# A change to a kernel

A Trainium2 kernel in raw Bass. Each change is traced through the code before it is run; then its result is given, and at the end why.

## The inputs

From the reference program:

~~~python
D_MODEL = 1024
BATCH = 1
SEQ = 1024
DEPTH = 1
CTX_LEN = 256
GRID_W = 64
GDN_HEADS = 4
GDN_DK = 128
GDN_DV = 128
GDN_CONV = 5
GDN_CHUNK = 64
DIFF_HEADS = 4
DIFF_DK = 64
DIFF_DV = 2 * DIFF_DK
Q_BLOCK = 128
ROPE_THETA = 10000.0
D_MIX = GDN_HEADS * GDN_DV + DIFF_HEADS * DIFF_DV
GDN_QK = GDN_HEADS * GDN_DK
GDN_QKV = 2 * GDN_QK + GDN_HEADS * GDN_DV
GDN_Z = GDN_HEADS * GDN_DV
GDN_GATES = 2 * GDN_HEADS
GDN_COLS = GDN_QKV + GDN_Z + 2 * GDN_GATES
DIFF_QK = DIFF_HEADS * 2 * DIFF_DK
DIFF_COLS = 2 * DIFF_QK + DIFF_HEADS * DIFF_DV
IN_COLS = GDN_COLS + DIFF_COLS
MOE_GROUPS = 4
EXPERTS_PER_GROUP = 8
N_EXPERTS = MOE_GROUPS * EXPERTS_PER_GROUP
TOPK_IN_GROUP = 2
D_EXPERT = 512
EXPERT_BLOCK = 128
LN_EPS = 1e-5
NORM_EPS = 1e-6
kernel_name = 'hybrid_gdn_diffattn_hmoe_block'
~~~

The reference program's inputs, by name, type and shape:

~~~text
x: float32 [1, 1024, 1024]
c: float32 [1, 1024]
ctx: float32 [1, 256, 1024]
c_ctx: float32 [1024]
w_ada: float32 [1, 1024, 6144]
b_ada: float32 [1, 6144]
w_in: float32 [1, 1024, 3600]
conv_w: float32 [1, 5, 1536]
gdn_a_log: float32 [1, 2, 4]
gdn_dt_bias: float32 [1, 2, 4]
gdn_norm_w: float32 [1, 128]
diff_lambda: float32 [1, 4, 64]
diff_norm_w: float32 [1, 128]
w_out: float32 [1, 1024, 1024]
ln1_g: float32 [1, 1024]
ln1_b: float32 [1, 1024]
w_router_group: float32 [1, 1024, 4]
b_router_group: float32 [1, 4]
w_router_expert: float32 [1, 1024, 32]
b_router_expert: float32 [1, 32]
w_expert_gate: float32 [1, 32, 1024, 512]
w_expert_up: float32 [1, 32, 1024, 512]
w_expert_down: float32 [1, 32, 512, 1024]
ln2_g: float32 [1, 1024]
ln2_b: float32 [1, 1024]
~~~

## The kernel

This version passes the check below. Parts that the changes do not touch are left out, as marked.

~~~python
import math
from contextlib import ExitStack, contextmanager
import numpy as np
import concourse.bass as bass
from concourse import mybir
F32 = mybir.dt.float32
I32 = mybir.dt.int32
F32R = mybir.dt.float32r
ALU = mybir.AluOpType
ACT = mybir.ActivationFunctionType
AX = mybir.AxisListType.X
P = 128
D = 1024
KD = D // P
SEQ, CTX = 1024, 256
TL, TC = SEQ // P, CTX // P
TT = TL + TC
TOK = SEQ + CTX
# ... lines 19 to 21 left out
NC = 512
CONV = 5
NMOD = 6 * D
NG, NE, EG = 4, 32, 8
DE = 512
SUB = 32
SUBS = P // SUB
QUADS = 2 * SEQ // P + NE // SUBS
BLOCKS = QUADS * SUBS
RANKS = BLOCKS + 4
PLAN_EXPERT, PLAN_QUADS, PLAN_EXPERTS, PLAN_BLOCKS = 0, NE, NE + 1, NE + 2
PLAN = PLAN_BLOCKS + 1
# ... lines 34 to 39 stand in the diff
LN_EPS, NORM_EPS = 1e-5, 1e-6
LAM_INIT = 0.8 - 0.6 * math.exp(0.0)
GDN_GATES_AT = 4 * HD
DIFF_AT = GDN_GATES_AT + 16
TAIL_AT = [DIFF_AT + HD, DIFF_AT, DIFF_AT + 2 * HD, 3 * HD]
BIG = 1.0e30
GATE_KINDS = 5
G_DECAY, G_NEGC, G_EGC, G_ETOT, G_TAIL = range(GATE_KINDS)
LEVELS32 = 5
class Link:
    def __init__(self, eng, sem):
        self.eng, self.sem, self.base, self.n = eng, sem, 0, 0
# ... lines 52 to 66 left out
class Machine:
    def __init__(self, nc, dram):
        self.nc, self.dram = nc, dram
        self.top, self.limit = 16512, 229312
        self.high = 229312 - 4 * (H * TOK + TT * HD + TT * 16)
        self.psum = nc.alloc_psum_tensor("psum", [P, 8 * NC], F32)
        self.keep = {}
    def sb(self, name, shape, dt=F32):
        size = 4 * int(np.prod(shape[1:]))
        t = self.nc.alloc_sbuf_tensor_at(name, shape, dt, offset=self.top)
        self.top += -(-size // 32) * 32
        assert self.top <= self.limit, f"{name} ends at {self.top}"
        return t
    def bank(self, b, n=NC, at=0):
        return self.psum[:, b * NC + at:b * NC + at + n]
    def sem(self, name, lasting=False):
        s = self.nc.alloc_semaphore(name)
        if not lasting:
            self.phase_sems.append(s)
        return s
    def scratch(self, name, shape, dt=F32):
        self.dram[name] = self.nc.dram_tensor(name, shape, dt, kind="Internal").ap()
        return self.dram[name]
def split_product(nc, out, x, w, first, final):
    for n, (a, b) in enumerate(((x[0], w[0]), (x[1], w[0]), (x[0], w[1]))):
        last = nc.tensor.matmul(out, a, b, start=(first and n == 0), stop=(final and n == 2))
    return last
def one(ap, i):
    return ap[bass.ds(i, 1)]
# ... lines 96 to 99 left out
def layer_norm_stats(nc, dve, link, st, mv, src, plain=False):
    for c in range(2):
        last = nc.vector.bn_stats(st[:, c, :], src[:, c * NC:(c + 1) * NC])
    link(last, plain=plain)
# ... lines 104 to 107 left out
class Modulation:
    def __init__(self, m, g, bank, ring, part):
        self.m, self.g, self.bank, self.ring, self.part = m, g, bank, ring, part
        self.loaded = [m.sem(f"ada_loaded{g}_{u}") for u in range(len(ring))]
        self.product, self.kept, self.turned, self.cols_kept = (
            m.sem(f"ada_{n}{g}") for n in ("product", "kept", "turned", "cols_kept"))
        self.w = m.dram["w_ada"].rearrange("(k p) (g n) -> g k p n", p=P, n=GW)
    def load(self, sp, k):
        u, n = k % len(self.ring), k // len(self.ring)
        if n:
            sp.wait_ge(self.product, k - len(self.ring) + 1)
        sp.dma_start(self.ring[u][:, :], self.w[self.g, k]).then_inc(self.loaded[u], 16)
    def multiply(self, pe, k):
        m, u, n = self.m, k % len(self.ring), k // len(self.ring)
        pe.wait_ge(self.loaded[u], 16 * n + 16)
# ... lines 123 to 130 left out
    def turn(self, pe, chunks, banks):
        m = self.m
        pe.wait_ge(self.kept, 1)
        for j in range(4):
            for c in chunks:
                at = 32 * c
                last = m.nc.tensor.matmul(m.bank(banks[c], 2, 2 * j), self.part[at:at + 32, j * P:(j + 1) * P],
                                          m.keep["ident"][at:at + 32, at:at + 2], start=True, stop=True, tile_position=(at, 0))
        last.then_inc(self.turned, 1)
    def keep_columns(self, dve, chunks, banks, first):
        m, modT = self.m, self.m.keep["modT"]
        dve.wait_ge(self.turned, 1)
        for n, c in enumerate(chunks):
            j = first + 4 * n
            last = m.nc.vector.tensor_copy(modT[:, j:j + 4, :], m.bank(banks[c], 8).rearrange("p (j r) -> p j r", r=2))
        last.then_inc(self.cols_kept, 1)
    def scale_columns(self, dve, scale):
        dve.wait_ge(self.cols_kept, 1)
        here = self.m.keep["modT"][:, scale * KD:(scale + 1) * KD, :]
        return self.m.nc.vector.tensor_scalar(here, here, 1.0, None, ALU.add)
def normed_input(m):
    nc, d = m.nc, m.dram
    mask = m.sb("mask", [P, 7, P])
    m.spare = {"masks": (m.top - 4 * 6 * P, m.top)}
    modT = m.sb("modT", [P, 5 * KD, 2])
# ... lines 156 to 158 left out
    m.keep.update(mask=mask, modT=modT, ident=mask[:, 0, :], ones=mask[:, 1, :], tri=[mask[:, 2, :], mask[:, 3, :]],
                  before=mask[:, 4, :], neg=[mask[:, 5, :], mask[:, 6, :]])
    m.keep.update(small=small, eps_ln=small[:, 68:69], eps_norm=small[:, 69:70])
    ident = m.keep["ident"]
    m.scratch("mod_rows", [6, D])
# ... lines 164 to 186 left out
    loaded = [m.sem(f"x_loaded{u}") for u in range(TT)]
# ... lines 188 to 199 left out
    with nc.Block() as block:
        @block.sync
        def _(sp):
            def load(t):
                sp.dma_start(xt[t][:, :], x[t]).then_inc(loaded[t], 16)
            load(0)
            sp.dma_start(craw[:, :, :], d["c_cols"].rearrange("p (k r) -> p k r", r=2)).then_inc(c_loaded, 16)
            sp.dma_start(small[:, :], d["small"]).then_inc(small_loaded, 16)
            load(1)
            sp.dma_start(mask[:, :, :], d["masks"].rearrange("p (s n) -> p s n", n=P)).then_inc(small_loaded, 16)
            for t in range(2, 7):
                load(t)
            for k in range(KD):
                if k < 3:
                    load(7 + k)
                ada.load(sp, k)
# ... lines 216 to 223 left out
        def _(act):
            def deviation(t):
                act.wait_ge(stats, t + 1)
                nc.scalar.activation(sd[t][:, :], mv[t][:, 1:2], ACT.Sqrt, bias=m.keep["eps_ln"]).then_inc(std, 1)
            def norm(t):
                act.wait_ge(shifted, t + 1)
                nc.scalar.activation(xt[t][:, :], xt[t][:, :], ACT.Identity, scale=sd[t][:, :], bias=nb[t][:, :]).then_inc(normed, 1)
# ... lines 231 to 233 left out
            def modulate(k, dst):
                for r, here in STREAMS:
                    last = nc.scalar.activation(dst[:, here], hT[:, k, here], ACT.Identity,
                                                scale=modT[:, KD + k, r:r + 1], bias=modT[:, k, r:r + 1])
# ... lines 238 to 256 left out
        def _(pe):
            def turn(t):
# ... lines 259 to 262 left out
                for k in range(KD):
                    last = nc.tensor.transpose(turned_x(t, k < LOW_K)[:, k % LOW_K, :], xt[t][:, k * P:(k + 1) * P], ident)
# ... lines 265 to 285 left out
        def _(dve):
            link = Link(dve, own)
            def measure(t):
                dve.wait_ge(loaded[t], 16)
# ... lines 290 to 298 left out
            def modulate(k):
                if k >= 2:
                    dve.wait_ge(rested, k - 1)
                for r, here in STREAMS:
                    last = nc.vector.tensor_scalar(h[k % 2][:, here], hT[:, k, here],
                                                   modT[:, KD + k, r:r + 1], modT[:, k, r:r + 1], ALU.mult, ALU.add)
# ... lines 305 to 323 left out
            for k in range(KD):
                if k in BY_ACT:
                    dve.wait_ge(by_act, BY_ACT.index(k) + 1)
                    src = made[k]
                else:
                    modulate(k)
                    src = h[k % 2]
                dve.wait_ge(headed, k + 1)
                nc.vector.tensor_tensor(hT_rest[:, k, :], src[:, :], hT_head[:, k, :], ALU.subtract).then_inc(rested, 1)
# ... lines 333 to 341 left out
def load_head(m, sp, c):
    if c == 0:
        sp.dma_start(m.keep["cw"][:, :], m.dram["conv_cols"]).then_inc(m.keep["cw_loaded"], 16)
    sp.dma_start(m.keep["wm"][c % 2][:, :, :], m.dram["w_in"][:, c * P:(c + 1) * P].rearrange("(k p) n -> p k n", p=P)
                 ).then_inc(m.keep["wm_loaded"][c % 2], 16)
def load_tail(m, sp, g):
    at, loaded = TAIL_AT[g], m.keep["wt_loaded"][g % 2]
    sp.dma_start(m.keep["wt"][g % 2][:, :, 0:NC], m.dram["w_in"][:, at:at + NC].rearrange("(k p) n -> p k n", p=P)).then_inc(loaded, 16)
    if TAIL_AT[g] == DIFF_AT + 2 * HD:
        gates = m.dram["w_in"][:, GDN_GATES_AT:DIFF_AT].rearrange("(k p) n -> p k n", p=P)
        sp.dma_start(m.keep["wt"][g % 2][:, :, NC:], gates).then_inc(loaded, 16)
# ... lines 353 to 355 left out
def delta_inputs(m):
    nc, d, ident, hT_head, hT_rest = (m.nc, m.dram, m.keep["ident"], m.keep["hT_head"], m.keep["hT_rest"])
# ... lines 358 to 378 left out
    raw = [m.sb(f"raw{u}", [P, TT, P]) for u in range(2)]
# ... lines 380 to 392 left out
    QK = 2 * H
# ... lines 394 to 399 left out
    with nc.Block() as block:
# ... lines 401 to 409 left out
        def _(pool):
# ... lines 411 to 414 left out
            for c in range(PARTS):
                u, h = c % 2, c % H
                if c >= H:
                    pool.wait_ge(normed if c < QK else kept, c + 1)
                    src = nrm[u] if c < QK else raw[u]
                    dst = d["k" if c < QK else "v"][:, :, h * P:(h + 1) * P].rearrange("t p n -> p t n")
                    pool.dma_start(dst, src[:, :, :]).then_inc(tok_stored[u], 16)
# ... lines 422 to 428 left out
        def _(pe):
# ... lines 430 to 439 left out
            def turn(c):
                pe.wait_ge(silued, c + 1)
                pe.wait_ge(kept, c)
                for t in range(tiles(c)):
                    at = t * P + (gap if t >= TL else 0)
                    last = nc.tensor.transpose(m.psum[:, 3 * NC + t * P:3 * NC + (t + 1) * P],
                                               act_out[c % 2][:, at:at + P], ident)
                last.then_inc(turned, 1)
            def turn_back(c):
                pe.wait_ge(normed, c + 1)
                for g, t0 in enumerate(range(0, tiles(c), 4)):
# ... lines 451 to 453 left out
                    for t in range(t0, min(t0 + 4, tiles(c))):
                        last = nc.tensor.transpose(m.bank(6 + n % 2, P, (t - t0) * P), nrm[c % 2][:, t, :], ident)
# ... lines 456 to 477 left out
        def _(act):
            for c in range(PARTS + 1):
# ... lines 480 to 485 left out
                if c < PARTS:
# ... lines 487 to 490 left out
                    if c >= H or c < 2:
                        src = m.psum[:, SEQ:TOK] if c >= H else hT_head[:, 0, SEQ:TOK]
                        nc.scalar.activation(padded[u][:, 2 * gap + SEQ:2 * gap + TOK], src, ACT.Copy)
# ... lines 494 to 509 left out
                if c:
# ... lines 511 to 517 left out
                    nc.scalar.activation(raw[u][:, 0:n, :], m.psum[:, 3 * NC:3 * NC + n * P].rearrange("p (t n) -> p t n", n=P),
                                         ACT.Copy).then_inc(kept, 1)
                    if b < QK:
                        act.wait_ge(summed, b + 1)
                        nc.scalar.activation(sd[:, :], ssq[:, :], ACT.Sqrt, bias=m.keep["eps_norm"]).then_inc(rooted, 1)
        @block.vector
        def _(dve):
# ... lines 525 to 534 left out
            for c in range(PARTS):
# ... lines 536 to 555 left out
                if 1 <= c <= QK:
# ... lines 557 to 563 left out
                    link(nc.vector.tensor_tensor(nrm[u][:, 0:n, :], raw[u][:, 0:n, :], raw[u][:, 0:n, :], ALU.mult))
# ... lines 565 to 573 left out
                    nc.vector.tensor_tensor(nrm[u][:, 0:n, :], raw[u][:, 0:n, :], sd[:, 0:n].unsqueeze(2).to_broadcast([P, n, P]),
                                            ALU.mult).then_inc(normed, 1)
    m.top = top
def token_inputs(m):
    nc, d, ident = m.nc, m.dram, m.keep["ident"]
# ... lines 579 to 602 left out
    g_loaded, g_own, folded, softened, gated, sums, rows_kept, rows_stored_, tailed, exped, exped_e, decayed = (
        m.sem("dg_" + n) for n in ("loaded", "own", "folded", "softened", "gated", "sums", "rows_kept", "rows_stored", "tailed", "exped",
                                   "exped_e", "decayed"))
    K, Q, V, Z = range(4)
    PREPARE = 3
    items = [(g, t) for g in range(4) for t in (FIRST_TILES if g == K else range(TT if g == V else TL))]
    ends = [sum(g <= e for g, _ in items) for e in range(4)]
    turning = ends[Q]
    small_loaded = m.sem("d_small_loaded")
    read, roped, turned, turned_kept = (m.sem("d_" + n) for n in ("read", "roped", "turned", "turned_kept"))
    proj, headed, split = (m.keep["d_" + n] for n in ("proj", "headed", "split"))
    kept, stored = m.sem("d_kept"), m.sem("d_stored")
    at = m.high + 4 * H * TOK
    wa = [nc.alloc_sbuf_tensor_at(f"wa_late{u}", [P, GW], F32, offset=at + 4 * GW * u) for u in range(2)]
    parts = [nc.alloc_sbuf_tensor_at("ada_part_late0", [P, PIECE], F32, offset=at + 4 * 2 * GW),
             nc.alloc_sbuf_tensor_at("ada_part_late1", [P, PIECE], F32, offset=at + 4 * (2 * GW + PIECE))]
    ada = [Modulation(m, g + 1, 3, wa, parts[g]) for g in range(2)]
    bias_loaded = [m.sem(f"ada_bias_loaded{g}") for g in range(2)]
    rows_stored, scaled = [m.sem(f"ada_rows_stored{g}") for g in range(2)], m.sem("ada_scaled")
    ADA_ITEMS = [[3, 3, 4, 5, 5, 6, 7, 8], [*range(10, 18)]]
    SHIFTS, SCALES = {2: 7, 3: 4}, {0: 5, 1: 6}
    own = m.sem("d_dve_link")
    stores = [(Q, t) for t in range(TL)] + [(Z, t) for t in range(TL)]
    def gate(k, r):
        return gates[:, :, :].rearrange("p t (k r h) -> p t k r h", k=2, r=2)[:, :, k, r, :]
    def span(g):
        return NC + 16 * (g == V)
    def right_bank(n):
        return m.bank((4, 7)[n % 2], NC + 16 - LEFT)
    def in_turn(before, item, after):
        for n, (g, t) in enumerate(items):
            if n == PREPARE + (ends[g - 1] if g else 0) and g + 1 < 4:
                before(g + 1)
            item(n, g, t)
            if 0 <= n - 2 < turning:
                after(n - 2, *items[n - 2])
    with nc.Block() as block:
        @block.sync
        def _(sp):
            sp.dma_start(rope[:, :, :, :], d["rope"].rearrange("(t p) (f n) -> p t f n", p=P, f=2)).then_inc(small_loaded, 16)
            sp.dma_start(rg[:, :, :, :], d["rep_gates"].rearrange("p (w r h) -> p w r h", w=2, r=2)).then_inc(g_loaded, 16)
            def store(n):
                g, t = stores[n]
                if g == Q:
                    sp.wait_ge(turned_kept, ends[K] + t + 1)
                else:
                    sp.wait_ge(kept, TT + t + 1)
                sp.dma_start(d["dqT" if g == Q else "z"][t], stage[:, :]).then_inc(stored, 16)
            def store_rows(g, chunks, to):
                sp.wait_ge(ada[g].kept, 1)
                for n, c in enumerate(chunks):
                    sp.dma_start(d["mod_rows"][to:to + 1, n * PIECE:(n + 1) * PIECE], parts[g][32 * c:32 * c + 1, :]
                                 ).then_inc(rows_stored[g], 16)
            def load_bias(g):
# ... lines 657 to 662 stand in the diff
                store(n)
            sp.wait_ge(proj, ends[Q])
            load_tail(m, sp, Z)
            sp.wait_ge(roped, turning)
# ... lines 667 to 672 stand in the diff
                for r in range(2):
                    ahead.load_k(sp, r, s)
            sp.dma_start(ahead.compact[:, :, :], d["compact"].rearrange("p (s n) -> p s n", n=P // 4)).then_inc(ahead.compact_loaded, 16)
            for n in range(TL, 2 * TL):
                store(n)
                if n == TL + 4:
                    sp.wait_ge(rows_kept, 1)
                    sp.dma_start(d["gc_rows"].rearrange("r q n -> q r n"), rows[:, :, :]).then_inc(rows_stored_, 16)
                elif n == TL + 5:
                    sp.wait_ge(rows_stored_, 16)
                    for s in range(2):
# ... lines 684 to 690 stand in the diff
            for part in ada:
                for k in range(KD):
                    if part is ada[1] and k < 2:
                        pool.wait_ge(ada[0].product, KD - 1 + k)
                    part.load(pool, k)
            for r in range(2):
                ahead.mask_row(pool, r, 0)
        @block.tensor
        def _(pe):
            def product_in_two(n, x, w, first, final):
                for i, (a, b) in enumerate(((x[0], w[0]), (x[1], w[0]), (x[0], w[1]))):
                    for out, part in ((m.bank(n % 3, LEFT), b[:, 0:LEFT]), (right_bank(n), b[:, LEFT:])):
# ... lines 703 to 741 left out
            def turn(n, g, t):
# ... lines 743 to 745 left out
                for h in range(H):
                    last = nc.tensor.transpose(m.bank(5 + n % 2, P, h * P), rc[:, h * P:(h + 1) * P], ident)
# ... lines 748 to 752 left out
        def _(act):
# ... lines 754 to 765 left out
            def item(n, g, t):
# ... lines 767 to 771 left out
                if g == V and t == 8:
                    act.wait_ge(ada[0].turned, 1)
                    act.wait_ge(rows_stored[0], 32)
                if g == V and t == 9:
                    act.wait_ge(ada[1].turned, 1)
                    act.wait_ge(rows_stored[1], 32)
# ... lines 778 to 789 left out
            def soften():
# ... lines 791 to 795 left out
                nc.scalar.activation(ge[:, :, :, :, :], ge[:, :, :, :, :], ACT.Ln, bias=1.0).then_inc(softened, 1)
# ... lines 797 to 804 left out
            def keep_turned(n, g, t):
                act.wait_ge(turned, n + 1)
                src = m.bank(5 + n % 2)
                if g == K:
                    dst, src = dkT[:, :, t * P:(t + 1) * P], src.rearrange("p (h n) -> p h n", h=H)
                else:
                    free_stage()
                    dst = stage[:, :]
                nc.scalar.activation(dst, src, ACT.Copy).then_inc(turned_kept, 1)
# ... lines 814 to 818 left out
        def _(dve):
# ... lines 820 to 862 left out
            def step_gates():
# ... lines 864 to 867 left out
                for k, dst in ((0, gx[:, B]), (1, gx[:, A])):
                    cp(dst[:, 0, TC:TT, :], gate(k, 0)[:, 0:TL, :])
                    cp(dst[:, 0, 0:TC, :], gate(k, 0)[:, TL:TT, :])
                    for s in range(TT):
                        last = cp(dst[:, 1, s, :], gate(k, 1)[:, TT - 1 - s, :])
# ... lines 873 to 908 left out
class DeltaAhead:
# ... lines 910 to 925 left out
    def load_row(self, sp, r, s):
        row = self.m.dram["gc_rows"][r, s * H:(s + 1) * H, :].rearrange("h n -> (h n)").unsqueeze(0).to_broadcast([P, HD])
        sp.dma_start(self.rowb[r][s % 2][:, :, :].rearrange("p h n -> p (h n)"), row).then_inc(self.row_loaded[r][s % 2], 16)
    def load_k(self, sp, r, s):
        here = slice(self.tile(r, s) * P, (self.tile(r, s) + 1) * P)
        sp.dma_start(self.kT[r][s % 3][:, :, :], self.m.dram["kT"][:, :, here].rearrange("h p n -> p h n")
# ... lines 932 to 936 left out
    def decay(self, act, r, s):
        self.pool_row.wait(act, "RM", r, s)
        for h in range(H):
            last = self.m.nc.scalar.activation(self.dec[r][:, h, :], self.rowb[r][s % 2][:, h, :], ACT.Exp,
                                               bias=self.m.keep["G"][:, r, s, G_DECAY, h:h + 1])
        self.act_front.done(last, "dec", r, s)
def delta_rule(m):
    nc, d = m.nc, m.dram
# ... lines 945 to 1022 left out
    with nc.Block() as block:
        @block.sync
        def _(sp):
# ... lines 1026 to 1029 left out
            def load_kq(r, s):
# ... lines 1031 to 1034 left out
                for src, dst in ((d["kT"], kT), (d["qT"], qT))[:1 + with_out(s)]:
                    sp.dma_start(dst[r][s % 3][:, :, :], src[:, :, here].rearrange("h p n -> p h n")).then_inc(kq_loaded[r][s % 3], 16)
            def load_v(r, s):
                ago(dve_scan, sp, "R", r, s, 2)
                src = d["v"][tile(r, s)].rearrange("p (h n) -> p h n", h=H)
                sp.dma_start(vt[r][s % 2][:, :, :], src).then_inc(v_loaded[r][s % 2], 16)
            def load_k(r, s):
                ago(pe_scan, sp, "KV", r, s, 2)
                src = d["k"][tile(r, s)].rearrange("p (h n) -> p h n", h=H)
                sp.dma_start(kt[r][s % 2][:, :, :], src).then_inc(k_loaded[r][s % 2], 16)
# ... lines 1045 to 1241 left out
        def _(act):
            def copy(dst, src, scale=1.0):
                return nc.scalar.activation(dst, src, ACT.Copy, scale=scale)
# ... lines 1245 to 1302 left out
        def _(dve):
# ... lines 1304 to 1310 left out
            def turned(dst, src):
                return nc.vector.transpose(dst[:, :, :].rearrange("p h n -> p (h n)"), src[:, :, :].rearrange("p h n -> p (h n)"))
# ... lines 1313 to 1435 left out
class HeadOutputs:
    def __init__(self, m):
# ... lines 1438 to 1445 left out
        self.loaded = [m.sem(f"g_loaded{u}", lasting=True) for u in range(2)]
# ... lines 1447 to 1450 left out
    def load(self, sp, t):
        d, u = self.m.dram, t % 2
        if t >= 2:
            sp.wait_ge(self.kept, t - 1)
        for dst, src in ((self.of[u][:, :], d["o"][0, t + TC]), (self.orv[u][:, :], d["o"][1, TT - 1 - t]), (self.z[u][:, :], d["z"][t]),
                         (self.Y[u][:, H:, :].rearrange("p h n -> p (h n)"), d["od"][t])):
            sp.dma_start(dst, src).then_inc(self.loaded[u], 16)
    def first_heads(self, t):
        return self.Y[t % 2][:, 0:H, :].rearrange("p h n -> p (h n)")
    def join(self, dve, t):
        u = t % 2
        dve.wait_ge(self.loaded[u], 64 * (t // 2) + 64)
# ... lines 1463 to 1470 left out
    def root(self, act, t):
        ms = self.ms[t % 2][:, :]
        act.wait_ge(self.summed, t + 1)
        self.m.nc.scalar.activation(ms, ms, ACT.Sqrt, bias=self.m.keep["eps_norm"], scale=1.0 / P).then_inc(self.rooted, 1)
# ... lines 1475 to 1484 left out
    def turn(self, pe, t):
# ... lines 1486 to 1490 left out
        for k in range(KD):
            last = m.nc.tensor.transpose(m.psum[:, k * P:(k + 1) * P], self.Y[t % 2][:, k, :], m.keep["ident"])
        last.then_inc(self.turned, 1)
    def keep(self, act, t):
        act.wait_ge(self.turned, t + 1)
        for g in range(2):
            last = self.m.nc.scalar.activation(self.yT[t % 2][:, g * H:(g + 1) * H, :].rearrange("p k n -> p (k n)"), self.m.bank(g),
                                               ACT.Copy, scale=self.m.keep["nw"][:, g:g + 1])
# ... lines 1499 to 1506 left out
def attention(m):
    nc, d, ident = m.nc, m.dram, m.keep["ident"]
# ... lines 1509 to 1514 left out
    m.after = m.top
# ... lines 1516 to 1524 left out
    SC = float(DK) ** -0.5
# ... lines 1526 to 1556 left out
    with nc.Block() as block:
        @block.sync
        def _(sp):
            sp.dma_start(lamr[:, :, :], d["rep_lambda"].rearrange("p (a n) -> p a n", n=DK)).then_inc(lam_loaded, 16)
            def load(t):
                sp.wait_ge(scored[0], H * (t - 1))
                sp.wait_ge(scored[1], H * (t - 1))
                sp.dma_start(qT[t % 2][:, :, :], d["dqT"][t].rearrange("p (h n) -> p h n", h=H)).then_inc(q_loaded[t % 2], 16)
# ... lines 1565 to 1569 left out
            for dst, src in ((nw[:, :], d["norm_cols"]),
                             (rep_mod[:, :], d["mod_rows"][2:3, :].to_broadcast([P, D])),
                             (w_out[:, :, :], d["w_out"].rearrange("(k p) n -> p k n", p=P))):
                sp.dma_start(dst, src).then_inc(w_loaded, 16)
            for t in range(TL):
                if t + 2 < TL:
                    load(t + 2)
                store(t)
                if 2 <= t < 4:
                    sp.wait_ge(stored[t - 2], 16)
                    outputs.load(sp, t - 2)
# ... lines 1581 to 1589 left out
        def _(pe):
# ... lines 1591 to 1606 left out
            def turn(n, g):
# ... lines 1608 to 1613 left out
                for t in range(t0, t0 + w):
                    last = nc.tensor.transpose(m.bank(6, P, (t - t0) * P), A[n % 2][:, t * P:(t + 1) * P], ident)
# ... lines 1616 to 1646 left out
        def _(act):
            def exp(n, c, a, z, part, done):
                act.wait_ge(maxed[c], n + 1)
                nc.scalar.activation(E[n % 2][c][:, a:z], scores(c, a, z), ACT.Exp, bias=mx[n % 2][c][:, 2:3],
                                     scale=SC, accum_out=rs[n % 2][c][:, part:part + 1]).then_inc(done, 1)
# ... lines 1652 to 1749 left out
def mixed_output(m):
    nc, d, ident, modT = m.nc, m.dram, m.keep["ident"], m.keep["modT"]
    raw = m.keep["raw"] = {"hidden": nc.alloc_sbuf_tensor_at("raw_hidden", [P, SLOTS, 2, KD, DE], F32, offset=COLD)}
# ... lines 1753 to 1779 left out
    with nc.Block() as block:
        @block.sync
        def _(sp):
# ... lines 1783 to 1797 left out
            for t in range(TL):
                if t + 2 < TL:
                    outputs.load(sp, t + 2)
# ... lines 1801 to 1812 left out
        def _(act):
            def deviation(w, t):
                act.wait_ge(stats[w], t + 1)
                nc.scalar.activation(sd[w][t % 2][:, :], mv[w][t % 2][:, 1:2], ACT.Sqrt, bias=m.keep["eps_ln"]).then_inc(std[w], 1)
            def keep_x(t):
# ... lines 1818 to 1820 left out
                for k in range(KD if t < TL - 1 else KD // 2):
                    if t == TL - 2 and k == 3:
                        deviation(0, TL - 1)
                    last = nc.scalar.activation(h2T[t % 2][:, k, :], m.bank(4 + k // 4)[:, k % 4 * P:(k % 4 + 1) * P], ACT.Identity,
                                                scale=modT[:, 4 * KD + k, 0:1], bias=modT[:, 3 * KD + k, 0:1])
                last.then_inc(x_kept, 1)
            def norm_again(t):
# ... lines 1828 to 1832 left out
                nc.scalar.activation(xn[u][:, :], x1[u][:, :], ACT.Identity, scale=sd[1][u][:, :], bias=nb[u][:, :]).then_inc(x_normed, 1)
# ... lines 1834 to 1836 left out
            def gate(t):
# ... lines 1838 to 1840 left out
            gate(2)
            outputs.keep(act, 1)
            for t in range(TL):
# ... lines 1844 to 1850 left out
                gate(t + 3)
# ... lines 1852 to 1856 left out
        def _(dve):
# ... lines 1858 to 1914 left out
            for k in range(KD // 2, KD):
                last = nc.vector.tensor_scalar(h2T[(TL - 1) % 2][:, k, :], m.bank(4 + k // 4)[:, k % 4 * P:(k % 4 + 1) * P],
                                               modT[:, 4 * KD + k, 0:1], modT[:, 3 * KD + k, 0:1], ALU.mult, ALU.add)
            last.then_inc(x_half_kept, 1)
        @block.tensor
        def _(pe):
# ... lines 1921 to 1932 left out
            def turn_x(t):
# ... lines 1934 to 1936 left out
                for k in range(KD):
                    last = nc.tensor.transpose(m.psum[:, 4 * NC + k * P:4 * NC + (k + 1) * P], xn[t % 2][:, k * P:(k + 1) * P], ident)
# ... lines 1939 to 1958 left out
                    turn_x(t - 1)
            route(TL - 2)
            turn_x(TL - 1)
            route(TL - 1)
    m.top, m.limit = m.after, HOT
def slot_of(place):
    return (place + 1) % SLOTS
def expert_loader(m, sp, place, u, copied=None):
    plan, raw, loaded = m.keep["plan"], m.keep["raw"], m.keep["raw_loaded"]
    e = sp.value_load(plan[0:1, bass.ds(place + PLAN_EXPERT, 1)], min_val=0, max_val=NE - 1)
    h = slot_of(u)
# ... lines 1970 to 1980 stand in the diff
        load("down", raw["down"][:, u % 2, :, :], loaded["down"][u % 2])
    return hidden, down
KE = DE // P
LONG = 8
def routing(m, block):
    nc, d, small = m.nc, m.dram, m.keep["small"]
    choice = m.keep["choice"]
    gate = m.keep["gate"] = m.sb("gate", [P, 2, TL])
    row = m.keep["row"] = m.sb("row", [P, 2, TL], I32)
    m.after_rows = m.top
    plan = m.keep["plan"] = m.sb("plan", [P, PLAN], I32)
    ranks = m.keep["ranks"] = m.sb("ranks", [P, RANKS], I32)
    tok = m.keep["tok"] = m.sb("tok", [P, QUADS + 2], I32)
# ... lines 1994 to 1999 stand in the diff
    routed = m.keep["routed"] = m.sem("r_routed")
    raw["down"] = m.sb("raw_down", [P, 2, DE // P, D])
    m.keep["now"] = {"hidden": m.sb("now_hidden", [P, 2, KD, DE]), "down": m.sb("now_down", [P, DE // P, D])}
    top = m.top
    ids, eg = m.keep["ids"], choice.eg
    N = NE
    sums_of = m.sb("r_sums_of", [P, 2, P], F32R)
    v = {n: m.sb("r_" + n, [P, TL]) for n in "gsum e2 den".split()}
    total, x, nblk, some, key, pos, ends, base = (m.sb("r_" + n, [P, NE]) for n in "total x nblk some key pos ends base".split())
    own_col = m.sb("r_own_col", [P, NE])
    key_col, pos_col, nblk_col, used, last_, planf = (m.sb("r_" + n, [P, 1]) for n in "key_col pos_col nblk_col used last planf".split())
# ... lines 2011 to 2021 left out
    part_of, in_part = m.sb("r_part_of", [P, PICKS]), m.sb("r_in_part", [P, PICKS])
    part_hot, row_hot = m.sb("r_part_hot", [P, PICKS, QUADS], F32R), m.sb("r_row_hot", [P, PICKS, P], F32R)
    is_part = m.sb("r_is_part", [P, PICKS, QUADS])
    dve_did, act_did, rounded, counted, chosen, keyed, sorted_, placed_, based = (
        m.sem("r_" + n) for n in "dve act rounded counted chosen keyed sorted placed based".split())
    ordered, order_turned, planned, listed, turned, picked, token_summed, token_ready = (
        m.sem("r_" + n) for n in "ordered order_turned planned listed turned picked token_summed token_ready".split())
    lowered = m.sem("r_lowered")
    EXACT = 12582912.0
    @block.sync
    def _(sp):
# ... lines 2033 to 2038 stand in the diff
                part()
    @block.gpsimd
    def _(pool):
        pool.wait_ge(token_ready, 1)
        for u in range(2):
            pool.indirect_dma_start(out=xg[u][:, :], out_offset=None, in_=d["xn2"],
                                    in_offset=bass.IndirectOffsetOnAxis(ap=tok[:, u:u + 1], axis=0)).then_inc(gathered[u], 16)
    @block.vector
    def _(dve):
        link = Link(dve, dve_did)
        tt, ts, red = nc.vector.tensor_tensor, nc.vector.tensor_scalar, nc.vector.tensor_reduce
        stt, cp = nc.vector.scalar_tensor_tensor, nc.vector.tensor_copy
        number = small[:, COUNT:COUNT + NE]
        identity = m.keep["ident"][:, 0:NE]
        def nearest(dst, src, scale, shift):
            link(ts(x_of(dst), src, scale, shift, ALU.mult, ALU.add))
            link(ts(x_of(dst), x_of(dst), EXACT, None, ALU.add))
            link(ts(dst, x_of(dst), -EXACT, None, ALU.add))
        def x_of(dst):
            return x[:, 0:dst.shape[-1]]
        def column(dst, values):
            link(tt(own_col[:, :], values, identity, ALU.mult))
            link(red(dst, own_col[:, :], AX, ALU.add))
# ... lines 2062 to 2128 left out
        link(ts(planf[:, :], planf[:, :], 1.0 / SUBS, None, ALU.mult))
# ... lines 2130 to 2139 left out
        link(nc.vector.reciprocal(gate[:, 0, :], v["den"][:, :]))
        link(tt(gate[:, 1, :], gate[:, 0, :], v["e2"][:, :], ALU.mult))
# ... lines 2142 to 2153 left out
    def _(pe):
        ones, before = sums_of[:, 0, :], sums_of[:, 1, :]
# ... lines 2156 to 2165 left out
        nc.tensor.matmul(m.psum[0:1, 6 * NC:6 * NC + P], lists[:, 0:1], m.keep["ident"], start=True, stop=True).then_inc(order_turned, 1)
# ... lines 2167 to 2172 left out
        nc.tensor.matmul(m.psum[0:1, 5 * NC:5 * NC + P], lists[:, 1:2], m.keep["ident"], start=True, stop=True).then_inc(turned, 1)
# ... lines 2174 to 2178 left out
def experts(m, block):
    nc, d, ident, modT, plan, ranks, tok = (m.nc, m.dram, *(m.keep[n] for n in ("ident", "modT", "plan", "ranks", "tok")))
    raw, loads = m.keep["raw"], m.keep["raw_loaded"]
# ... lines 2182 to 2184 left out
    rep_ln = m.keep["late_ln"] = nc.alloc_sbuf_tensor_at("j_rep_ln", [P, 2, D], F32, offset=COLD + 4 * D * TL)
    early = m.keep["early"] = m.sem("j_early", lasting=True)
    WIDE = D // SUBS
    U2 = range(2)
    now = m.keep["now"]
    xg, gathered = m.keep["xg"], m.keep["gathered"]
    yo = [m.sb(f"i_y{u}", [P, SUBS, WIDE]) for u in U2]
    assert m.top <= COLD
    m.top, m.limit = m.spare["masks"]
    hs = m.sb("i_silu", [P, P])
    hh = [m.sb(f"i_h{u}", [P, P]) for u in U2]
    hT = [m.sb(f"i_hT{u}", [P, P]) for u in U2]
# ... lines 2197 to 2203 stand in the diff
    all_stored = m.sem("i_all_stored")
    nothing_ready, nothing_stored = m.sem("i_nothing_ready"), m.sem("i_nothing_stored")
    stored = [m.sem(f"i_stored{u}") for u in U2]
    x_turned = [m.sem(f"i_x_turned{u}") for u in U2]
    x_kept = [m.sem(f"i_x_kept{u}") for u in U2]
    silued, mixed, h_turned, y_kept = (m.sem("i_" + n) for n in ("silued", "mixed", "h_turned", "y_kept"))
    ybt = d["yb"].rearrange("(q s p) (j n) -> q j p s n", s=SUBS, p=SUB, j=SUBS)
    ybq = d["yb"].rearrange("(q p) n -> q p n", p=P)
    LOW = 2 * SEQ // P
    X_PARTS = ((0, 3), (3, 6), (6, 8), (8, 8))
    def blocks(eng, start=None, block=None, end=None):
        nb = eng.value_load(plan[0:1, PLAN_BLOCKS:], min_val=LOW * SUBS, max_val=BLOCKS)
# ... lines 2216 to 2218 left out
        with ExitStack() as deeper:
            for q in range(QUADS):
                if q >= LOW:
                    deeper.enter_context(eng.If(nb > q * SUBS))
                run(start, q, q // 2, q % 2)
                with ExitStack() as inner:
                    for s in range(SUBS if block else 0):
                        if q >= LOW and s:
                            inner.enter_context(eng.If(nb > q * SUBS + s))
                        block(q, q // 2, q % 2, s)
                run(end, q, q // 2, q % 2)
        return nb
    def place_of(eng, b):
        return eng.value_load(ranks[0:1, b:b + 1], min_val=0, max_val=NE - 1)
    def third(value):
        return (value * 43) >> 7
    def wait_down_loaded(eng, place):
        eng.wait_ge(loads["down"][0], ((place >> 1) + 1) * 16)
        eng.wait_ge(loads["down"][1], (((place + 1) >> 1) + 1) * 16)
    def down_slot(place, k):
# ... lines 2239 to 2244 stand in the diff
        return ap.rearrange("p w (b j x) -> p j w b x", j=SUBS, x=SUB)[:, j]
    def hidden_bank(s):
        return m.bank(2 + s % 2, 2 * P)
    def down_bank(s):
        return m.bank(5 + s % 2, WIDE)
    @block.sync
    def _(sp):
        sp.wait_ge(routed, 1)
        experts_ = sp.value_load(plan[0:1, PLAN_EXPERTS:PLAN_EXPERTS + 1], min_val=2, max_val=NE)
        nq = sp.value_load(plan[0:1, PLAN_QUADS:PLAN_QUADS + 1], min_val=LOW, max_val=QUADS)
        def follow(place, u):
# ... lines 2256 to 2264 left out
        sp.wait_ge(copied["hidden"], experts_ * KD)
# ... lines 2266 to 2269 left out
        with sp.Fori(0, QUADS - LOW) as j:
            with sp.If(nq < j + LOW + 1):
                sp.dma_start(flat(one(ybq, j + LOW)).rearrange("p (k n) -> p k n", k=KD), nothing[:, :].unsqueeze(1).to_broadcast([P, KD, D // KD])).then_inc(nothing_stored, 16)
# ... lines 2273 to 2277 left out
    def _(pool):
        def gather(q, i, u):
            pool.wait_ge(x_turned[u], i)
            pool.indirect_dma_start(out=xg[u][:, :], out_offset=None, in_=d["xn2"],
                                    in_offset=bass.IndirectOffsetOnAxis(ap=tok[:, q:q + 1], axis=0)).then_inc(gathered[u], 16)
        pool.wait_ge(routed, 1)
        nc.gpsimd.memset(nothing[:, :], 0.0).then_inc(nothing_ready, 1)
        blocks(pool, start=lambda q, i, u: gather(q + 2, i + 1, u))
    @block.tensor
    def _(pe):
        def turn_x(i, u):
# ... lines 2289 to 2295 stand in the diff
            for k in ks:
                for j in range(SUBS):
                    last = nc.tensor.matmul(by_blocks(hidden_bank(s)[j * SUB:(j + 1) * SUB, :]), xm[u][:, k, s * SUB:(s + 1) * SUB],
                                            columns_of(now["hidden"][:, :, k, :], j), start=(k == 0), stop=(k == KD - 1),
                                            tile_position=(0, j * SUB))
                last.then_inc(used["hidden"], 1)
        def down(b, s, place):
            pe.wait_ge(h_turned, b + 1)
            if b >= 1:
                pe.wait_ge(y_kept, b - 1)
            pe.wait_ge(copied["down"], place * KE + KE)
            for k in range(KE):
                for j in range(SUBS):
# ... lines 2309 to 2312 left out
        def body(q, i, u, s):
            b = q * SUBS + s
            here, after = place_of(pe, b), place_of(pe, b + 1)
            v, r = (u, s + 1) if s + 1 < SUBS else (1 - u, 0)
# ... lines 2317 to 2319 left out
            hidden(b + 1, v, r, after, range(KD // 2))
            hidden(b + 1, v, r, after, range(KD // 2, KD))
# ... lines 2322 to 2324 left out
        first = place_of(pe, 0)
        for k in range(KD):
            if k < KD - 1:
                pe.wait_ge(first_kept, k + 1)
            else:
                pe.wait_ge(x_kept[0], 1)
            hidden(0, 0, 0, first, range(k, k + 1))
        blocks(pe, lambda q, i, u: turn_x(i + u, 1 - u), body)
    @block.scalar
    def _(act):
        def shape(i, u, ks):
            if ks[0] == 0:
# ... lines 2337 to 2343 stand in the diff
                last.then_inc(x_kept[u], 1)
        def gate(b, s):
            act.wait_ge(used["hidden"], b * KD + KD)
            act.wait_ge(mixed, b)
            nc.scalar.activation(hs[:, :], hidden_bank(s)[:, 0:P], ACT.Silu).then_inc(silued, 1)
        def copy_down(place, b):
            wait_down_loaded(act, place)
            for k in range(KE):
                act.wait_ge(used["down"], b * KE + k + 1)
                nc.scalar.activation(now["down"][:, k, :], down_slot(place, k), ACT.Copy).then_inc(copied["down"], 1)
        def body(q, i, u, s):
            b = q * SUBS + s
            here, after = place_of(act, b), place_of(act, b + 1)
            if X_PARTS[s][0] < X_PARTS[s][1]:
                shape(i + u, 1 - u, X_PARTS[s])
            gate(b + 1, (s + 1) % SUBS)
            with act.If(here < after):
                copy_down(here + 1, b)
            if q >= LOW or s == SUBS - 1:
                act.wait_ge(y_kept, b + 1)
        def store(q, i, u):
            for j in range(SUBS):
# ... lines 2366 to 2371 stand in the diff
            nc.scalar.activation(now["down"][:, k, :], raw["down"][:, 0, k, :], ACT.Copy).then_inc(copied["down"], 1)
        gate(0, 0)
        nq = (blocks(act, block=body, end=store) + (SUBS - 1)) >> 2
        act.wait_ge(stored[0], ((nq + 1) >> 1) * (16 * SUBS))
        act.wait_ge(stored[1], (nq >> 1) * (16 * SUBS))
        act.sem_inc(all_stored, 1)
    @block.vector
    def _(dve):
        def copy_hidden(at, counts, b):
            for first in range(SLOTS):
                dve.wait_ge(loads["hidden"][slot_of(first)], counts[first])
            loaded = raw["hidden"][:, bass.ds(at, 1), :, :, :].rearrange("p a w k n -> p (a w) k n")
            for k in range(KD):
                dve.wait_ge(used["hidden"], b * KD + k + 1)
                nc.vector.tensor_copy(now["hidden"][:, :, k, :], loaded[:, :, k, :]).then_inc(copied["hidden"], 1)
# ... lines 2387 to 2390 left out
        def keep_y(b, i, u, s):
            dve.wait_ge(used["down"], b * KE + KE)
            if s == 0:
                dve.wait_ge(stored[u], 16 * SUBS * i)
            nc.vector.tensor_tensor(yo[u][:, s, :], down_bank(s), rep_g[:, :], ALU.mult).then_inc(y_kept, 1)
# ... lines 2396 to 2398 left out
            dve.wait_ge(mixed, b + 1)
            if b >= 2:
                dve.wait_ge(used["down"], (b - 1) * KE)
            nc.vector.transpose(hT[s % 2][:, :], hh[s % 2][:, :]).then_inc(h_turned, 1)
        def body(q, i, u, s):
            b = q * SUBS + s
            if q > LOW and s == 0:
                ahead[:] = [place_of(dve, b + 1), look(b + 2)]
            after, (later, at, counts) = ahead
            with dve.If(after < later):
                copy_hidden(at, counts, b + 1)
            ahead[:] = [later, look(b + 3)]
# ... lines 2411 to 2417 stand in the diff
        for k in range(KD):
            nc.vector.tensor_copy(now["hidden"][:, :, k, :], raw["hidden"][:, slot_of(0), :, k, :]).then_inc(copied["hidden"], 1)
        here, (after, at, counts) = place_of(dve, 0), look(1)
        with dve.If(here < after):
            copy_hidden(at, counts, 0)
        ahead = [after, look(2)]
        mix(0, 0)
        blocks(dve, block=body)
    m.top = top
def combine(m):
    nc, d, gate, row, ident = m.nc, m.dram, m.keep["gate"], m.keep["row"], m.keep["ident"]
    x1, rep_ln, early = m.keep["x1"], m.keep["late_ln"], m.keep["early"]
# ... lines 2430 to 2445 left out
    with nc.Block() as block:
# ... lines 2447 to 2487 left out
        def _(dve):
            link = Link(dve, own)
            tt, stt = nc.vector.tensor_tensor, nc.vector.scalar_tensor_tensor
            nc.vector.tensor_scalar(by_alpha[:, :], ident, ALPHA, None, ALU.mult)
            tt(by_gate[:, :, :, :].rearrange("p j t n -> p (j t) n"), ident.unsqueeze(1).to_broadcast([P, 2 * TL, P]),
               gate[:, :, :].rearrange("p j t -> p (j t)").unsqueeze(2).to_broadcast([P, 2 * TL, P]), ALU.mult).then_inc(diagonal, 1)
# ... lines 2494 to 2516 left out
        def _(act):
            def deviation(t):
                act.wait_ge(stats, t + 1)
                nc.scalar.activation(sd[t][:, :], mv[t][:, 1:2], ACT.Sqrt, bias=m.keep["eps_ln"]).then_inc(std, 1)
            def scale(t):
                act.wait_ge(inverted, t + 1)
                act.wait_ge(centred, t + 1)
                nc.scalar.activation(acc[t][:, :], acc[t][:, :], ACT.Identity, scale=sd[t][:, :]).then_inc(scaled, 1)
            for t in range(TL):
                deviation(t)
                if t in BY_POOL:
                    scale(t)
def program(nc, dram):
    m = Machine(nc, dram)
# ... lines 2531 to 2568 left out
def kernel(x, c, ctx, c_ctx, w_ada, b_ada, w_in, conv_w, gdn_a_log, gdn_dt_bias, gdn_norm_w,
# ... lines 2570 to 2594 left out
    dram = {}
    for name, a in arrays.items():
        a = arrays[name] = np.ascontiguousarray(a)
        dram[name] = nc.dram_tensor("in_" + name, a.shape, mybir.dt.from_np(a.dtype), kind="ExternalInput").ap()
    dram["out"] = nc.dram_tensor("out", (SEQ, D), F32, kind="ExternalOutput").ap()
    program(nc, dram)
    r = run(nc, [{"in_" + k: a for k, a in arrays.items()}], core_ids=[0])
    return r.results[0]["out"].reshape(1, SEQ, D)
~~~

## The check

Each version is built for the chip and then run in the instruction-level simulator with its race detector on. The run must end, and the outputs must be finite and agree with the reference within bounds. A version can fail by a data race, a semaphore race, a deadlock, NaN or inf, wrong values, a read of memory that it has not written, or a refusal by the build. The simulator fills memory that was never written with NaN and refuses most reads of bytes that still belong to an earlier tile. The race detector takes semaphore waits and drains, with what follows from them, as order. Queue order serves between TensorE's matmuls and transposes, except in the row-tile case below; on another engine it does not order a compute instruction's write after an earlier compute instruction's read, whatever the distance. It also counts as data races, when nothing orders them, two engines on one PSUM bank and 32-partition quadrant, reads included; two matmuls from different row tiles of one tiling mode into one bank and quadrant; and two Pool instructions in which different Q7 cores both read or both write the same 16 partitions, the cores being counted from each operand's start partition. A wait on an engine's compute instruction covers its earlier compute instructions. Most reads of SBUF or PSUM bytes last written under another tensor's name are refused, padding included.

## Change 1, to the kernel above

~~~diff
--- before.py
+++ after.py
@@ -34,6 +34,7 @@
 COUNT = 96
 SMALL = COUNT + P
 SLOTS = 3
+RUN = 8
 HOT = 229312 - 4 * 4 * KD * DE
 COLD = HOT - 4 * 2 * KD * DE
 ALPHA = 2.0 ** 0.25
@@ -657,6 +658,7 @@
                 sp.dma_start(parts[g][:, :], d["b_rows"][:, (g + 1) * PIECE:(g + 2) * PIECE]).then_inc(bias_loaded[g], 16)
             load_bias(0)
             store_rows(0, (0, 1), 2)
+            store_rows(0, (2, 3), 3)
             sp.wait_ge(proj, ends[K])
             load_tail(m, sp, V)
             for n in range(TL - 2):
@@ -667,6 +669,7 @@
             load_bias(1)
             for n in range(TL - 2, TL):
                 store(n)
+            store_rows(1, (0, 1), 4)
             store_rows(1, (2, 3), 5)
             sp.wait_ge(proj, ends[V])
             for s in range(2):
@@ -684,7 +687,7 @@
                         for r in range(2):
                             ahead.load_row(sp, r, s)
             for g in range(2):
-                sp.wait_ge(rows_stored[g], 32)
+                sp.wait_ge(rows_stored[g], 64)
             sp.wait_ge(stored, 16 * 2 * TL)
         @block.gpsimd
         def _(pool):
@@ -1970,11 +1973,14 @@
     def load(n, dst, done):
         src = m.dram[f"w_{n}"].rearrange("e (k p) n -> e p k n", p=P)
         sp.dma_start(dst, one(src, e).rearrange("e p k n -> (e p) k n")).then_inc(done, 16)
+    def load_runs(n, dst, done):
+        src = m.dram[f"w_{n}"].rearrange("e (a p r) n -> e p a (r n)", p=P, r=RUN)
+        sp.dma_start(dst.rearrange("p (a r) n -> p a (r n)", r=RUN), one(src, e).rearrange("e p a n -> (e p) a n")).then_inc(done, 16)
     def hidden():
         if copied and place is not SLOTS - 1:
             sp.wait_ge(copied["hidden"], (place - (SLOTS - 1)) * KD)
-        load("gate", raw["hidden"][:, h, 0, :, :], loaded["hidden"][h])
-        load("up", raw["hidden"][:, h, 1, :, :], loaded["hidden"][h])
+        load_runs("gate", raw["hidden"][:, h, 0, :, :], loaded["hidden"][h])
+        load_runs("up", raw["hidden"][:, h, 1, :, :], loaded["hidden"][h])
     def down():
         if copied:
             sp.wait_ge(copied["down"], (place - 1) * KE)
@@ -1994,6 +2000,7 @@
     raw = m.keep["raw"]
     m.keep["raw_loaded"] = {n: [m.sem(f"w_{n}_loaded{u}", lasting=True) for u in range(k)] for n, k in (("hidden", SLOTS), ("down", 2))}
     rep_g = m.keep["rep_g"] = m.sb("rep_g", [P, D // SUBS])
+    run_mod = m.keep["run_mod"] = m.sb("run_mod", [P, 2, KD])
     xg = m.keep["xg"] = [m.sb(f"i_x{u}", [P, D]) for u in range(2)]
     gathered = m.keep["gathered"] = [m.sem(f"i_gathered{u}", lasting=True) for u in range(2)]
     gate_loaded = m.keep["gate_loaded"] = m.sem("r_gate_loaded")
@@ -2033,6 +2040,9 @@
         for j in range(SUBS):
             here = d["mod_rows"][5:6, j * (D // SUBS):(j + 1) * (D // SUBS)]
             sp.dma_start(rep_g[j * SUB:(j + 1) * SUB, :], here.to_broadcast([SUB, D // SUBS])).then_inc(gate_loaded, 16)
+        for w in range(2):
+            sp.dma_start(run_mod[:, w, :].rearrange("p (a r) -> p a r", r=RUN),
+                         d["mod_rows"][3 + w].rearrange("(a p r) -> p a r", p=P, r=RUN)).then_inc(gate_loaded, 16)
         sp.wait_ge(planned, 1)
         for place in range(2):
             for part in expert_loader(m, sp, place, place):
@@ -2197,7 +2207,7 @@
     nothing = m.sb("i_nothing", [P, D // KD])
     m.top, m.limit = m.spare["choice"]
     xm = [m.sb(f"i_xm{u}", [P, KD, P]) for u in U2]
-    rep_g = m.keep["rep_g"]
+    rep_g, run_mod, mod_ready = m.keep["rep_g"], m.keep["run_mod"], m.sem("i_mod_ready")
     routed, gate_loaded, first_kept = m.keep["routed"], m.keep["gate_loaded"], m.sem("i_first_kept")
     copied = {n: m.sem(f"i_{n}_copied") for n in now}
     used = {n: m.sem(f"i_{n}_used") for n in now}
@@ -2239,6 +2249,8 @@
         return raw["down"][:, bass.ds(place & 1, 1), k, :].rearrange("p a n -> p (a n)")
     def hidden_slot(place):
         return nc.s_assert_within(place + 1 - third(place + 1) * SLOTS, 0, SLOTS - 1)
+    def run_columns(x, k):
+        return x[:, :].rearrange("t (a p r) -> t a r p", p=P, r=RUN)[:, k // RUN, k % RUN, :]
     def by_blocks(ap):
         return ap.rearrange("p (w b x) -> p w b x", w=2, x=SUB)
     def columns_of(ap, j):
@@ -2289,7 +2301,7 @@
             pe.wait_ge(gathered[u], 16 * i + 16)
             pe.wait_ge(x_kept[1 - u], i + u)
             for k in range(KD):
-                last = nc.tensor.transpose(m.bank(k // 4)[:, k % 4 * P:(k % 4 + 1) * P], xg[u][:, k * P:(k + 1) * P], ident)
+                last = nc.tensor.transpose(m.bank(k // 4)[:, k % 4 * P:(k % 4 + 1) * P], run_columns(xg[u], k), ident)
             last.then_inc(x_turned[u], 1)
         def hidden(b, u, s, place, ks):
             pe.wait_ge(copied["hidden"], place * KD + ks[-1] + 1)
@@ -2337,7 +2349,7 @@
                 act.wait_ge(x_turned[u], i + 1)
             for k in range(*ks):
                 last = nc.scalar.activation(xm[u][:, k, :], m.bank(k // 4)[:, k % 4 * P:(k % 4 + 1) * P], ACT.Identity,
-                                            scale=modT[:, 4 * KD + k, 0:1], bias=modT[:, 3 * KD + k, 0:1])
+                                            scale=run_mod[:, 1, k:k + 1], bias=run_mod[:, 0, k:k + 1])
                 if i == 0 and u == 0 and k < KD - 1:
                     last.then_inc(first_kept, 1)
             if ks[1] == KD:
@@ -2366,6 +2378,7 @@
                 act.dma_start(ybt[q, j], yo[u][j * SUB:(j + 1) * SUB, :, :]).then_inc(stored[u], 16)
         act.wait_ge(routed, 1)
         act.sem_inc(loads["down"][1], 16)
+        act.wait_ge(mod_ready, 1)
         shape(0, 0, (0, KD))
         act.wait_ge(loads["down"][0], 16)
         for k in range(KE):
@@ -2411,7 +2424,8 @@
             mix(b + 1, (s + 1) % SUBS)
             keep_y(b, i, u, s)
         dve.wait_ge(routed, 1)
-        dve.wait_ge(gate_loaded, 16 * SUBS)
+        dve.wait_ge(gate_loaded, 16 * (SUBS + 2))
+        nc.vector.tensor_scalar(run_mod[:, 1, :], run_mod[:, 1, :], 1.0, None, ALU.add).then_inc(mod_ready, 1)
         for first in range(1, SLOTS):
             dve.sem_inc(loads["hidden"][slot_of(first)], 32)
         dve.wait_ge(loads["hidden"][slot_of(0)], 32)
~~~

### Trace

1. The hunks in order.
   - Constants: adds `RUN = 8`.
   - `token_inputs`, SP: adds `store_rows(0, (2, 3), 3)`. It reads `parts[0]`, writes `mod_rows` row 3 and adds 2 × 16 to `rows_stored[0]`.
   - SP: adds `store_rows(1, (0, 1), 4)`, the same for `parts[1]`, row 4 and `rows_stored[1]`.
   - SP: the closing wait goes from 32 to 64.
   - `expert_loader`: gate and up go through `load_runs`; down keeps `load`.
   - `routing`: new SBUF tile `run_mod` [128, 2, 8].
   - `routing`, SP: two DMAs fill it, +32 on `gate_loaded`.
   - `experts`: new semaphore `mod_ready`.
   - `experts`: new helper `run_columns`.
   - PE `turn_x`: transposes strided columns of `xg[u]`.
   - ACT `shape`: scale and bias come from `run_mod`.
   - ACT: waits `mod_ready` ≥ 1.
   - DVE: waits `gate_loaded` ≥ 96, adds 1.0 to the scale half, increments `mod_ready`.

2. Are the stored rows the right ones? There are 6·1024 modulation columns. The bias piece for group g+1 and four chunks of 512 (`PIECE`) give 2048 columns per group. `ada[0]` is group 1, columns 2048 to 4095, so chunks 0 and 1 are row 2 and chunks 2 and 3 are row 3. `ada[1]` is group 2, so chunks 0 and 1 are row 4 and chunks 2 and 3 are row 5. `parts[g][32 * c:32 * c + 1, :]` is the r = 0 row, matching the old `modT[..., 0:1]`. Rows 3 and 4 match the indices `3 * KD + k` and `4 * KD + k`. The values agree.

3. Who else uses `rows_stored`? Each `store_rows` issues two DMAs of +16. Per group the total was 32 or is now 64: group 0 gets (0,1) then (2,3), group 1 likewise. SP's last wait is 64, the full total. ACT has its own waits: `if g == V and t == 8:` followed by `act.wait_ge(ada[0].turned, 1)` and `act.wait_ge(rows_stored[0], 32)`, and at t == 9 `act.wait_ge(rows_stored[1], 32)`. No hunk touches those lines, so they still say 32.

4. What do those waits protect? The overlay starts at `at = m.high + 4 * H * TOK`. The two `wa` buffers take 2 · 2048 floats, which is eight tiles of 512 floats. `ada_part_late0` follows at float 4096 and `ada_part_late1` at 4608. `m.high` was sized as `H * TOK + TT * HD + TT * 16`, so the region after the first `H * TOK` floats is the ten V tiles of 512. Tile 8 starts at float 4096 and tile 9 at 4608, exactly `parts[0]` and `parts[1]`. The write of the V tile itself stands in left-out lines, but the placement of the waits at t = 8 and 9 agrees with it.

5. Do the values order the four stores before ACT goes on? SP issues DMAs S0, S1 (row 2) and S2, S3 (row 3) without a wait between them: the inner `sp.wait_ge(ada[g].kept, 1)` of the second call is already met. All four can be in flight on one semaphore. The Trainium skill's DMA page states that completion is not FIFO per issuing engine, that each of up to 16 engines posts its own +1, and that with DMAs sharing a semaphore an intermediate value does not say whose bytes have landed. So 32 can be met by S0+S1, by S2+S3, or by a mixture of partial increments. Before the change 32 was the total, so it could only mean both stores had finished.

6. Could another edge close it? `ada[0].turned` is a PE increment and says nothing of the DMAs. SP's 64 wait is at the end of its own stream and is not passed on to ACT. SP's following `proj` and `store` waits do not wait on the rows either. ACT's V items need PE and `wt` loads, which increment other semaphores. No printed line closes it. The same trace for group 1: (0,1)→4 and (2,3)→5 are issued back to back, total 64, ACT waits 32.

7. Consequence. On ACT's stream the wait of 32 comes first, and unordered increments can meet it. Behind the group 1 wait lies the possible overwrite of `parts[1]` while one of that group's stores still reads it. On a usual schedule the values would be right, because the small stores finish long before V tile 8; the fault is in the ordering.

8. Could the new stores deadlock? They need `ada[g].kept`, already required by the existing neighbours in the same place. 64 is reached by four DMAs. No cycle appears.

9. Does the weight layout agree? "(a p r)" with p = 128 and r = 8 gives a = 1, so partition p, run r holds row 8p + r. The destination is [128, 1, 4096] and the source, after merging e, is [128, 1, 4096]. Each run is 16 KiB. `run_columns` takes columns 8p + k at step 8, and the transpose puts feature 8p + k on partition p in slot k. `run_mod[:, w, k]` holds `mod_rows[3 + w][8p + k]`. Weights, activations and modulation index the same feature, and the contraction over p and k covers all 1024.

10. Operands: the transpose input is fp32 in SBUF with a 32-byte step inside one partition, partitions from dim 0. ACT's scale and bias are [128, 1] columns of SBUF. The DVE add is SBUF to SBUF. All are legal forms; the strided read costs only speed.

11. Are `run_mod`'s first reads ordered? Two DMAs write it, and `gate_loaded` totals 16·(4 + 2) = 96, exactly DVE's new wait. DVE adds 1 and increments `mod_ready`; ACT waits for 1 before `shape(0, 0, ...)`, and later shapes follow on ACT. The bias half is covered by that same wait. Row 4 comes raw, without the +1 that `modT` receives separately, so one addition is right. `mod_rows` rows 3 and 4 are complete at the end of `token_inputs` through the 64 wait.

12. Space grows by 64 bytes per partition under `assert m.top <= COLD`; the total cannot be formed from printed lines.

13. Weighing: layout, modulation and new loads agree. The remaining fault is ACT's stale `rows_stored[g]` ≥ 32 against a total of 64 from four unordered DMAs. It stands on every schedule as an ordering fault. The wait that different increments can meet is encountered before the overwrite of `parts[0]`, so a semaphore race is expected first, with a data race on the `parts` bytes as the close alternative.

Verdict before the run: it fails with a semaphore race (chance of passing: 6 in 100).

### Result

The version failed with a semaphore race.

~~~text
SemaphoreRace: Activation (I-3845) waits for semaphore $158 ada_rows_stored0 >= 32, which can be met by SP (I-2353) (incremented it to 16), SP (I-2354) (incremented it to 32) and also by SP (I-2356) (incremented it to 48), SP (I-2357) (incremented it to 64): on hardware the wait may pass after either.
~~~

## Trying a fix

Steps 3, 5 and 13 found this fault: ACT's `rows_stored[0]` wait stayed at 32 while I-2353, I-2354, I-2356 and I-2357 carry `ada_rows_stored0` to 64 unordered. The repair tried here counts all four stores. The `rows_stored[1]` wait at t == 9 has the same slip and is mended too.

~~~diff
--- before.py
+++ after.py
@@ -775,8 +775,8 @@
                 if g == V and t == 8:
                     act.wait_ge(ada[0].turned, 1)
-                    act.wait_ge(rows_stored[0], 32)
+                    act.wait_ge(rows_stored[0], 64)
                 if g == V and t == 9:
                     act.wait_ge(ada[1].turned, 1)
-                    act.wait_ge(rows_stored[1], 32)
+                    act.wait_ge(rows_stored[1], 64)
                 if g == Z:
                     free_stage()
~~~

With 64 as the full total of four DMAs of 16, no subset can meet either wait, and `parts[g]` is read out before V tiles 8 and 9. SP issues all four stores of each group before its wait on `proj` for `ends[V]`, so no cycle shows among printed lines. A second fault could still hide behind this one, such as the space that `run_mod` takes or a left-out wait with an old count, but the trace found layout and counts in agreement. Chance of passing: 86 in 100.

The patched version passed the check.

The run confirms that waits for 64 on both groups pass the check, though the patched version was not run on a chip. The patch cures the fault: ACT passes only when all four stores of a group have landed, and the whole change stays. What it gives up is that ACT also waits for the two added stores, which read `parts[g]` too. The forecast's V tiles over `parts` rest on left-out lines. The group 1 edit was not tested alone.

## Why change 1 failed

A wait for at least a count orders the increments it names only if no increment outside them can stand in for one. An extra increment is safe when it is ordered after the wait, or after the increments that the wait counted; the added stores were ordered after neither. Before the change, 32 was the full total of each semaphore, so nothing could stand in. On a chip the wait could pass early; harm needs ACT to overwrite `parts` before a small store has read it, which no run shown tested.

The trace in hindsight. The forecast before the run was right. Step 5 decided it, and step 3 supplied the untouched ACT waits. Steps 4 and 7 rest partly on left-out lines: the V tile's write at tiles 8 and 9 is inferred from the offsets, 4096 and 4608 floats, which agree on recount if `GW` is 2048 and `PIECE` 512, constants that are not printed. Steps 8 to 11 hold: 96 for `gate_loaded`, one run of 8 rows per partition. The patched version keeps those hunks and passed, which also answers the space question of step 12 for the build. The data race named as the alternative in step 13 was not reported in either version; in the patched one ACT waits for the added stores as well, so its pass does not show whether that race was there.

To carry over. When a change adds DMAs that increment an existing semaphore, find every wait on it, on all engines: a wait left at the old total becomes an intermediate value that different DMAs can meet, unless the added increments are ordered after the wait or after the increments that it counted.
